# A change to a kernel

A Trainium2 kernel in raw Bass. Each change is traced through the code before it is run; then its result is given, and at the end why.

## The inputs

From the reference program:

~~~python
D_MODEL = 1024
BATCH = 1
SEQ = 512
DEPTH = 2
HEAD_DIM = 64
N_HEADS_A = 6
DILATED_PATTERNS = ((128, 1), (512, 4), (2048, 16))
N_HEADS_B = 6
Q_LORA_RANK = 384
KV_LORA_RANK = 256
QK_NOPE_DIM = 64
QK_ROPE_DIM = 32
V_HEAD_DIM = 64
ROPE_BASE = 10000.0
MLA_Q_BLOCK = 128
N_HEADS_C = 4
GRID_W = 64
NA_ROWS = 8
NA_COLS = 16
NA_COL_BLOCK = 16
NA_COL_SPAN = 32
WIDTH_A = N_HEADS_A * HEAD_DIM
WIDTH_B = N_HEADS_B * V_HEAD_DIM
WIDTH_C = N_HEADS_C * HEAD_DIM
MIX_WIDTH = WIDTH_A + WIDTH_B + WIDTH_C
SPLIT_SIZES = (WIDTH_A, WIDTH_A, WIDTH_A, Q_LORA_RANK, KV_LORA_RANK, QK_ROPE_DIM, WIDTH_C, WIDTH_C, WIDTH_C)
IN_COLS = sum(SPLIT_SIZES)
D_FF = 2816
N_EXPERTS = 8
TOP_K = 2
D_FF_EXPERT = 3584
MOE_BLOCK = 128
RMS_EPS = 1e-6
NEG_INF = -1e30
kernel_name = "hybrid_dilated_mla_neighbourhood_moe_encoder"
_drawn_inputs = setup_inputs
def setup_inputs(seed: int = 0) -> dict:
    key = jax.random.key(seed)
    ks = jax.random.split(key, 24)
    f32 = jnp.float32
    n_dense = (DEPTH + 1) // 2
    n_moe = DEPTH // 2
    res = (2 * DEPTH) ** -0.5
    def normal(k, shape, fan_in, gain=1.0):
        return jax.random.normal(k, shape, f32) * (gain * fan_in ** -0.5)
    def norm_gain(k, shape):
        return 1.0 + 0.02 * jax.random.normal(k, shape, f32)
    return {
        "x": jax.random.normal(ks[0], (BATCH, SEQ, D_MODEL), f32),
        "g_mix": norm_gain(ks[1], (DEPTH, D_MODEL)),
        "w_in": normal(ks[2], (DEPTH, D_MODEL, IN_COLS), D_MODEL),
        "g_q": norm_gain(ks[3], (DEPTH, Q_LORA_RANK)),
        "g_kv": norm_gain(ks[4], (DEPTH, KV_LORA_RANK)),
        "w_uq": normal(ks[5], (DEPTH, Q_LORA_RANK, N_HEADS_B * (QK_NOPE_DIM + QK_ROPE_DIM)), Q_LORA_RANK),
        "w_ukv": normal(ks[6], (DEPTH, KV_LORA_RANK, N_HEADS_B * (QK_NOPE_DIM + V_HEAD_DIM)), KV_LORA_RANK),
        "rpb": 0.1 * jax.random.normal(ks[7], (DEPTH, N_HEADS_C, 2 * NA_ROWS - 1, 2 * NA_COLS - 1), f32),
        "g_out_a": norm_gain(ks[8], (DEPTH, WIDTH_A)),
        "g_out_b": norm_gain(ks[9], (DEPTH, WIDTH_B)),
        "g_out_c": norm_gain(ks[10], (DEPTH, WIDTH_C)),
        "w_o": normal(ks[11], (DEPTH, MIX_WIDTH, D_MODEL), MIX_WIDTH, res),
        "g_ffn": norm_gain(ks[12], (DEPTH, D_MODEL)),
        "w1": normal(ks[13], (n_dense, D_MODEL, D_FF), D_MODEL),
        "w3": normal(ks[14], (n_dense, D_MODEL, D_FF), D_MODEL),
        "w2": normal(ks[15], (n_dense, D_FF, D_MODEL), D_FF, res),
        "w_router": normal(ks[16], (n_moe, D_MODEL, N_EXPERTS), D_MODEL),
        "e_w1": normal(ks[17], (n_moe, N_EXPERTS, D_MODEL, D_FF_EXPERT), D_MODEL),
        "e_w3": normal(ks[18], (n_moe, N_EXPERTS, D_MODEL, D_FF_EXPERT), D_MODEL),
        "e_w2": normal(ks[19], (n_moe, N_EXPERTS, D_FF_EXPERT, D_MODEL), D_FF_EXPERT, res),
        "g_final": norm_gain(ks[20], (D_MODEL,)),
    }
def setup_inputs(seed=0):
    import zlib
    import numpy as np
    out = dict(_drawn_inputs(seed))
    spreads = {}
    factors = {'g_q': 5.59,
     'g_kv': 3.313,
     'g_out_a': 4.992,
     'g_out_b': 4.04,
     'g_out_c': 5.026,
     'g_ffn': 3.173,
     'g_final': 2.965}
    for name, (base, spread) in spreads.items():
        noise = np.random.default_rng([zlib.crc32(name.encode()), seed]).standard_normal(out[name].shape)
        drawn = base * np.exp(spread * noise) if base else spread * noise
        out[name] = __import__('jax').numpy.asarray(drawn.astype(out[name].dtype))
    for name, factor in factors.items():
        out[name] = (out[name] * factor).astype(out[name].dtype)
    return out
~~~

## The kernel

This version passes the check below. Parts that the changes do not touch are left out, as marked.

~~~python
from contextlib import ExitStack
import concourse.bass as bass
from concourse import mybir
F32 = mybir.dt.float32
F32R = mybir.dt.float32r
U32 = mybir.dt.uint32
I32 = mybir.dt.int32
ALU = mybir.AluOpType
ACT = mybir.ActivationFunctionType
AX = mybir.AxisListType
P = 128
SEQ, D, LAYERS = 512, 1024, 2
NT = SEQ // P
ND = D // P
HD = 64
HA, HB, HC = 6, 6, 4
NH = HA + HB + HC
RQ, RKV, ROPE = 384, 256, 32
QKB = HD + ROPE
WA, WB, WC = HA * HD, HB * HD, HC * HD
IN_COLS = 3 * WA + RQ + RKV + ROPE + 3 * WC
COL_QA, COL_KA, COL_VA = 0, WA, 2 * WA
COL_B = 3 * WA
COL_QC = COL_B + RQ + RKV + ROPE
COL_KC, COL_VC = COL_QC + WC, COL_QC + 2 * WC
DB = RQ + RKV + ROPE
DFF = 2816
NE, DFE = 8, 3584
GRID, NAR, NAC = 64, 8, 16
EPS = 1e-6
NEG = -1e30
STRIP = 2 * SEQ - P
UNIT = 2 * P
NU = (2 * SEQ) // UNIT + NE - 1
PADW = 128
RING = 6144
T_ID = 0
T_EPS = T_ID + P
T_COS = T_EPS + 1
T_SIN = T_COS + NT * HB * 16
T_DIST = T_SIN + NT * HB * 16
T_AMASK = T_DIST + STRIP
T_CMASK = T_AMASK + STRIP
T_TRI = T_CMASK + GRID
T_ONES = T_TRI + P
T_UNIT = T_ONES + P
T_E = T_UNIT + NU * NE
T_W = T_E + NE
PAIRS = [("A", 0), ("A", 1), ("A", 2), ("B", 0), ("B", 1), ("B", 2), ("C", 0), ("C", 1)]
STEPS = NH * NT
FT = DFF // P
FE = DFE // P
ARENA = 25472
ROWS = 2 * D
FC = 4
CHUNKS = FE // FC
SLOTS = 7
SLOT = ND * FC * P
PARTS = 3 * CHUNKS
EHS = 4
GIVEN_GU, GIVEN_FREE, GIVEN_Y, GIVEN_TURN = FE, 4, 4, 2
Y_TURNS = {2: (0, 1), 4: (2, 3)}
CLASSES = [128, 132, 136, 140, 144, 148, 152, 156, 160, 168, 176, 184, 192, 208, 224, 256]
HIGH = -(1 << 12)
WS = 3
VS = 3
GROUPS = [(0, WA), (WA, WA + WB), (WA + WB, D)]
CH = DFF // UNIT
SLOPES = [2.0 ** (-8.0 * (h + 1) / HA) for h in range(HA)]
QSCALE = {"A": HD ** -0.5, "B": QKB ** -0.5, "C": HD ** -0.5}
ROT = 6
def front_jobs():
    j = []
    for t in range(NT + 1):
        j += [(("hT", t, i), "AD"[i]) for i in range(2)] if t < NT else []
        j += [(("cb", t - 1, i), "AD"[i]) for i in range(2)] if t else []
    j += [(("v", t, i), "AD"[i]) for t in range(NT) for i in range(2)]
    j += [(("cT", t, i), "AD"[i]) for t in range(NT) for i in range(2)]
    j += [(("qn", t, i), "A") for t in range(NT) for i in range(2)]
    j += [(("kvn", t, i), "D") for t in range(NT) for i in range(2)]
    j += prep_jobs(0)
    j += [(("S", 0), "D"), (("S", 1), "D")]
    for g in range(STEPS):
        if g + 2 < STEPS:
            j.append((("S", g + 2), "X" if PAIRS[(g + 2) // 8][0] == "B" else "D"))
        j.append((("PT", g), "AD"[g % 2]))
        p, k = g // 8, g % 8
        if p + 1 < len(PAIRS):
            j += prep_at(p + 1, k)
    for t in range(NT + 1):
        j += [(("yT", t, i), "AD"[i]) for i in range(2)] if t < NT else []
        j += [(("op", t - 1, 0), "D")] if t else []
    return j
def second_norm_jobs(l):
    j = []
    for t in range(NT + 2):
        j += [(("op", t, 1), "D")] if t < NT else []
        j += [(("h2", t - 1, i), "AD"[i]) for i in range(2)] if 1 <= t <= NT else []
        j += [(("lg", t - 2), "D")] if t >= 2 and l == LAYERS - 1 else []
    return j
def prep_jobs(p):
    if PAIRS[p][0] == "B":
        return [(("qk", p, w, i), "D") for i in range(2) for w in range(2)]
    return [(("qk", p, w), "D") for w in range(2)]
def prep_at(p, k):
    js = prep_jobs(p)
    at = [1, 2, 3, 4] if len(js) == 4 else [1, 3]
    return [js[at.index(k)]] if k in at else []
def dense_jobs():
    j = [((m, f), "AD"[m == "u"]) for f in range(FT) for m in ("g", "u")]
    j += [(("d", i, t), "D") for i in range(2) for t in range(NT)]
    return j
def moe_front_jobs():
    return [(("lt",), "D"), (("rk",), "D")]
def split_order():
    order = [("w", 0), ("w", 1), ("x", 0), ("w", 2), ("x", 1), ("x", 2), ("x", 3)]
    order += [("w", j) for j in range(WS, 2 * FT)] + [("h", 0), ("v", 0), ("v", 1)]
    for f in range(1, FT):
        order += [("h", f), ("v", f + 1)]
    return order + [("v", n) for n in range(FT + 1, 2 * FT)]
SPLITS = split_order()
def split_of(kind, j):
    return SPLITS.index((kind, j))
class Jobs:
    def __init__(self):
        self.at, self.who, self.nth, self.count = {}, [], [], {"A": 0, "D": 0, "X": 0}
        self.exps = 0
        for l in range(LAYERS):
            for name, who in front_jobs() + second_norm_jobs(l) + (dense_jobs() if l == 0 else moe_front_jobs()):
                self.at[(l,) + name] = len(self.who)
                self.who.append(who)
                if who == "X":
                    self.nth.append(l * STEPS + name[1] + 1)
                else:
                    self.count[who] += 1
                    self.nth.append(self.count[who])
        self.n = len(self.who)
    def bank(self, *name):
        return self.at[name] % ROT
    def filled(self, *name):
        return self.at[name] + 1
    def emptied(self, *name):
        return self.nth[self.at[name]]
def trunk(nc, a):
    J = Jobs()
    ctx = ExitStack()
    with ctx:
        def sb(name, cols, dt=F32, rows=P):
            return ctx.enter_context(nc.sbuf_tensor(name, [rows, cols], dt))
        def sem(name):
            return ctx.enter_context(nc.semaphore(name))
        ps = ctx.enter_context(nc.psum_tensor("ps", [P, 8, 512], F32))
# ... lines 153 to 156 left out
        ring = sb("weight_ring", 2 * RING)
# ... lines 158 to 163 left out
        def part(n):
            s = off[0]
            off[0] += n
            assert off[0] <= ARENA, off[0]
            return A0[:, s:s + n]
        lat = part(NT * DB + 5 * SEQ)
        qk = part(2 * 2 * 2 * SEQ)
# ... lines 171 to 185 left out
        ql4 = q_low[:, :].rearrange("p (b h s) -> p b h s", b=2, h=2)
        qkh = qk_high[:, :].rearrange("p (b w h s) -> p b w h s", b=2, w=2, h=2)
        kl4 = k_low[:, :].rearrange("p (b h s) -> p b h s", b=2, h=2)
        cn = lat[:, 0:NT * DB].rearrange("p (t c) -> p t c", t=NT)
        cT = lat[:, NT * DB:].rearrange("p (k s) -> p k s", k=5)
        on = lat[:, 0:NT * D].rearrange("p (t d) -> p t d", t=NT)
# ... lines 192 to 220 left out
        at = (FT + 22) * SEQ
        high = A0[:, at:at + 2 * D].rearrange("p (b k c) -> p b k c", b=2, k=ND)
# ... lines 223 to 236 left out
        at = 4 * D + (SLOTS - 3) * SLOT
# ... lines 238 to 247 left out
        XT = hT[:, 0:ND * UNIT].rearrange("p (k s) -> p k s", k=ND)
        back = A0[:, 0:8 * D].rearrange("p (n d) -> p n d", n=2 * NT)
        used = [0]
        def rt(*shape):
            n = 1
            for d in shape:
                n *= d
            v = gains[:, 2 * D + used[0]:2 * D + used[0] + n]
            used[0] += n
            return v.rearrange("p (a b) -> p a b", a=shape[0]) if len(shape) == 2 else v
# ... lines 258 to 270 left out
        rows_dram = nc.dram_tensor("rows_by_slot", [(NU + 2) * UNIT, D], F32).ap()
        y_dram = nc.dram_tensor("results_by_slot", [(NU + 1) * UNIT, D], F32).ap()
        pad_dram = nc.dram_tensor("padded_bias", [GRID, LAYERS * HC * 15, PADW], F32).ap()
# ... lines 274 to 278 left out
        rpb_in, pad_set, pad_out = sem("position_bias_loaded"), sem("pad_set"), sem("pad_stored")
        filled = sem("banks_filled")
        heads_high = sem("high_parts_of_heads_made")
        emptied = {"A": sem("banks_emptied_by_act"), "D": sem("banks_emptied_by_dve"), "X": sem("exponentials_done")}
        sq_done, rms_ready = sem("square_sums_done"), sem("rms_ready")
        h_ready = sem("normed_rows_ready")
        lat_ready = sem("latents_normed")
        rope_ready = sem("rope_done")
# ... lines 287 to 307 left out
        entries = []
        def wsrc(ap, c0, n):
            return ap[:, c0:c0 + n].rearrange("(k p) c -> p k c", p=P)
        def entry(key, loads, last):
            entries.append((key, loads, last))
        for l in range(LAYERS):
# ... lines 314 to 316 left out
                  (l, "v", NT - 1, 1))
            entry((l, "uq"), [(0, 3, HB * QKB, wsrc(w_uq, 0, HB * QKB)),
                              (3 * HB * QKB, 2, HB * P, wsrc(w_ukv, 0, HB * P))], (l, "kvn", NT - 1, 1))
            entry((l, "qkA"), [(0, 8, 2 * WA, wsrc(w_in, COL_QA, 2 * WA))], (l, "qk", 2, 1))
            entry((l, "qkC"), [(0, 8, 2 * WC, wsrc(w_in, COL_QC, 2 * WC))], (l, "qk", 7, 1))
            for i in range(2):
                entry((l, "o", i), [(0, 8, 512, wsrc(w_o, 512 * i, 512))], (l, "op", NT - 1, i))
            if l == 0:
# ... lines 325 to 337 left out
        for n, e in enumerate(entries):
            loads_to[n % 2] += 16 * len(e[1])
            full_at.append(loads_to[n % 2])
        def wview(key, i=0):
            n = n_of[key]
            o, k, c, _ = entries[n][1][i]
            s = (n % 2) * RING + o
            return ring[:, s:s + k * c].rearrange("p (k c) -> p k c", k=k)
        def layer_gains(l):
            return [(g_mix, a["g_mix"][l]), (g_ffn, a["g_ffn"][l]),
                    (g_out[:, 0:WA], a["g_out_a"][l]), (g_out[:, WA:WA + WB], a["g_out_b"][l]),
                    (g_out[:, WA + WB:], a["g_out_c"][l]), (g_q, a["g_q"][l]), (g_kv, a["g_kv"][l])]
        NG = 7
        block = ctx.enter_context(nc.Block())
        def parts_free(engine, kind, j):
            if kind == "w" and j >= WS:
                engine.wait_ge(filled, J.filled(0, "gu"[(j - WS) % 2], (j - WS) // 2))
            elif kind == "v" and j < VS:
                engine.wait_ge(filled, J.filled(0, "u", FT - 2 if j < 2 else FT - 1))
            elif kind == "v" and j - VS == FT - 1:
                engine.wait_ge(filled, J.filled(0, "d", 0, NT - 1))
            elif kind == "v":
                engine.wait_ge(w2_used, j - VS + 1 - (j - VS >= FT))
        @block.sync
        def _(sp):
# ... lines 363 to 381 left out
            L = LAYERS - 1
            def load_part(e, p):
                c, m = divmod(p, 3)
                if m < 2:
                    src = a[("e_w1", "e_w3")[m]][0][e][:, c * FC * P:(c + 1) * FC * P].rearrange("(k p) c -> p k c", p=P)
                    sp.dma_start(gate_up[p % SLOTS], src).then_inc(slot_in[p % SLOTS], 16)
                else:
                    src = a["e_w2"][0][e][c * FC * P:(c + 1) * FC * P, :].rearrange("(f p) c -> p f c", p=P)
                    sp.dma_start(down[p % SLOTS], src).then_inc(slot_in[p % SLOTS], 16)
            def slot_used(u, p):
                c, m = divmod(p, 3)
                sp.wait_ge(dn_done if m == 2 else gu_filled, u * FE + (c * FC + FC + GIVEN_GU))
# ... lines 394 to 501 left out
        def _(pe):
            pe.wait_ge(ident_in, 16)
            def take(*name):
                n = J.at[name]
                if n >= ROT:
                    pe.wait_ge(emptied[J.who[n - ROT]], J.nth[n - ROT])
                return ps[:, n % ROT, :]
            def arrived(key):
                n = n_of[key]
                pe.wait_ge(loaded[n % 2], full_at[n])
            def emptied_upto(*name):
                pe.wait_ge(emptied[J.who[J.at[name]]], J.emptied(*name))
            def turn(job, srcs):
                b = take(*job)
                for i, s in enumerate(srcs):
                    w = s.shape[1]
                    last = nc.tensor.transpose(b[0:w, i * P:(i + 1) * P], s, ident)
                last.then_inc(filled, 1)
            def rows_times(job, lhsT, w, kt, t, c0, n):
                b = take(*job)
                for k in range(kt):
                    last = nc.tensor.matmul(b[:, 0:n], lhsT[:, k, t * P:(t + 1) * P], w[:, k, c0:c0 + n],
                                            start=(k == 0), stop=(k == kt - 1))
                last.then_inc(filled, 1)
            def cols_times(job, w, c0):
                b = take(*job)
                for k in range(ND):
                    last = nc.tensor.matmul(b[:, :], w[:, k, c0:c0 + P], hT3[:, k, :],
                                            start=(k == 0), stop=(k == ND - 1))
                last.then_inc(filled, 1)
            def parts_made(n):
                pe.wait_ge(low_made, n + 1)
                pe.wait_ge(high_made, n + 1)
            def norm_turn(l, name, t):
                rows = h4 if name == "h2" else mixed
                pe.wait_ge(h_ready, (2 * l + (name == "h2")) * NT + t + 1)
                for i in range(2):
                    turn((l, name, t, i), [rows[:, t, (4 * i + k) * P:(4 * i + k + 1) * P] for k in range(4)])
            def turned_rows_stored(l, name, t):
                emptied_upto(l, name, t, 0)
                emptied_upto(l, name, t, 1)
            def prep(l, name):
                p, w = name[1], name[2]
                kind, pp = PAIRS[p]
                if kind == "B":
                    h = 2 * pp + name[3]
                    src = kvn4 if w else qn4
                    turn((l,) + name, [src[:, t, h, 0:QKB] for t in range(NT)])
                    return
                key = (l, "qk" + kind)
                arrived(key)
                cols_times((l,) + name, wview(key), (WA if kind == "A" else WC) * w + P * pp)
            def logits(t):
                turned_rows_stored(LAYERS - 1, "h2", t)
                b = take(LAYERS - 1, "lg", t)
                for k in range(ND):
                    last = nc.tensor.matmul(b[0:NE, 0:P], wr[:, k, :], hT3[:, k, t * P:(t + 1) * P],
                                            start=(k == 0), stop=(k == ND - 1))
                last.then_inc(filled, 1)
            for l in range(LAYERS):
                wb = wview((l, "b"))
# ... lines 563 to 590 left out
                def scores(g):
# ... lines 592 to 598 left out
                    if kind == "B":
# ... lines 600 to 602 left out
                        nc.tensor.matmul(b[:, :], ql4[0:QKB, p % 2, i, at], k, start=False, stop=False)
                        nc.tensor.matmul(b[:, :], q, k, start=False, stop=True).then_inc(filled, 1)
                        return
                    q = qkh[:, p % 2, 0, i, t * P:(t + 1) * P]
                    nc.tensor.matmul(b[:, :], q, kl4[:, p % 2, i, :], start=True, stop=False)
                    nc.tensor.matmul(b[:, :], q, qkh[:, p % 2, 1, i, :], start=False, stop=True).then_inc(filled, 1)
                scores(0)
                scores(1)
                def weigh(g):
                    h, t = divmod(g, NT)
                    p, i = divmod(h, 2)
                    kind, pp = PAIRS[p]
                    emptied_upto(l, "PT", g)
                    if t == 0 and l * NH + h >= 2:
                        pe.wait_ge(o_out, l * NH + h - 1)
                    ob = ps[:, ROT + h % 2, :]
                    for k in range(NT):
                        if kind == "B":
                            v = kvn4[:, k, 2 * pp + i, HD:160]
                        else:
                            c = P * pp + (WA if kind == "C" else 0)
                            v = vac3[:, k, c:c + P]
                        last = nc.tensor.matmul(ob[:, t * P:t * P + v.shape[1]], pt[:, g % 2, k * P:(k + 1) * P], v,
                                                start=(k == 0), stop=(k == NT - 1))
                    last.then_inc(pv_done, 1)
                for g in range(STEPS):
# ... lines 629 to 632 left out
                    turn((l, "PT", g), [pr[:, g % 3, k * P:(k + 1) * P] for k in range(NT)])
                    if g:
                        weigh(g - 1)
                    if p + 1 < len(PAIRS):
                        for name, _ in prep_at(p + 1, g % 8):
                            if PAIRS[p + 1][0] == "B":
                                pe.wait_ge(rope_ready, l + 1)
                            prep(l, name)
                weigh(STEPS - 1)
                arrived((l, "o", 0))
                for t in range(NT + 1):
                    if t < NT:
# ... lines 645 to 661 left out
                if l == 0:
                    for j in range(2 * FT):
                        b = take(l, "gu"[j % 2], j // 2)
                        parts_made(max(split_of("w", j), split_of("x", NT - 1)))
                        for k in range(ND):
                            for w, xx in ((1, xh3), (0, xl3), (0, xh3)):
                                last = nc.tensor.matmul(b, w5[:, j % WS, w, k, :], xx[:, k, :],
                                                        start=(k == 0 and w == 1), stop=(k == ND - 1 and xx is xh3 and w == 0))
                        last.then_inc(filled, 1)
                    for i in range(2):
                        banks = []
                        def product(f, t):
                            v = v_parts[(i * FT + f) % VS]
                            parts = ((hl3[f], 0), (hh3[:, f, :], 1), (hh3[:, f, :], 0))
                            for n, (h, j) in enumerate(parts):
                                last = nc.tensor.matmul(banks[t], h[:, t * P:(t + 1) * P], v[:, j, :],
                                                        start=(f == 0 and n == 0), stop=(f == FT - 1 and n == 2))
                            return last
# ... lines 680 to 722 left out
            def rows_turned(i):
                for k in range(2):
                    for r in range(2):
                        last = nc.tensor.transpose(ps[:, 6 + i % 2, (2 * k + r) * P:(2 * k + r + 1) * P],
                                                   rows[:, r, (2 * i + k) * P:(2 * i + k + 1) * P], ident)
                last.then_inc(turned, 1)
            def next_rows_turned(u, i):
                pe.wait_ge(rows_in, u * 16 + 16)
                pe.wait_ge(turn_out, u * 8 + (4 + i + 3 + GIVEN_TURN))
                rows_turned(i)
            def results_turned(u, i):
                pe.wait_ge(y_out, u * 4 + GIVEN_Y)
                pe.wait_ge(turn_out, u * 8 + (i + 3 + GIVEN_TURN))
                for r in range(2):
                    for k in range(2):
                        last = nc.tensor.transpose(ps[:, 6 + i % 2, (2 * r + k) * P:(2 * r + k + 1) * P],
                                                   yT[:, 2 * i + k, r * P:(r + 1) * P], ident)
                last.then_inc(turned, 1)
            def part_in(u, p):
                pe.wait_ge(slot_in[p % SLOTS], (u * (PARTS // SLOTS) + (p // SLOTS + 1)) * 16)
            def gate_up_step(u, f, n):
                c, i = divmod(f, FC)
                pe.wait_ge(gu_free, u * FE + (f - 1 + GIVEN_FREE))
                for m in range(2):
                    if i == 0:
                        part_in(u, 3 * c + m)
                    w = gate_up[(3 * c + m) % SLOTS]
                    for k in range(ND):
                        last = nc.tensor.matmul(ps[:, f % 2, m * UNIT:m * UNIT + n], w[:, k, i * P:(i + 1) * P],
                                                XT[:, k, 0:n], start=(k == 0), stop=(k == ND - 1))
                last.then_inc(gu_filled, 1)
# ... lines 754 to 785 left out
            def body_of(n):
                return f"unit_of_up_to_{n}"
# ... lines 788 to 813 left out
        def _(act):
            def bank(*name):
                act.wait_ge(filled, J.filled(*name))
                return ps[:, J.bank(*name), :]
            def copy_out(dst, job, n=512):
                nc.scalar.copy(dst, bank(*job)[:, 0:n]).then_inc(emptied["A"], 1)
            roots = [0, 0]
            def root(n):
                roots[0] += 1
                act.wait_ge(sq_done, roots[0])
                nc.scalar.activation(rms[:, 0:n], ssq[:, 0:n], ACT.Sqrt).then_inc(rms_ready, 1)
            links = [0]
            def square(src, col, scratch=hr[:, 1, :]):
                n = src.shape[1]
                if links[0]:
                    act.wait_ge(act_link, links[0])
                links[0] += 1
                nc.scalar.activation(scratch[:, 0:n], src, ACT.Square, scale=n ** -0.5,
                                     accum_out=ssq[:, col:col + 1]).then_inc(act_link, 1)
            def own_root(c0, c1):
                roots[1] += 1
                act.wait_ge(act_link, links[0])
                nc.scalar.activation(rms[:, c0:c1], ssq[:, c0:c1], ACT.Sqrt, bias=eps).then_inc(rms_ready, 1)
            def x_root(t, *scratch):
                square(x3[:, t, :], t, *scratch)
                own_root(t, t + 1)
            def group(l, i):
                c0, c1 = GROUPS[i]
                act.wait_ge(o_out, l * NH + c1 // HD)
                for t in range(NT):
                    square(on[:, t, c0:c1], 3 * t + i)
            act.wait_ge(ident_in, 16)
            def split(job):
                l, name, t, i = job
                return hT3[:, 4 * i:4 * i + 4, t * P:(t + 1) * P]
            def prep(l, name):
                p, w = name[1], name[2]
                kind, pp = PAIRS[p]
                if kind == "B":
                    b = bank(l, *name)
                    nc.scalar.copy(qkh[0:QKB, p % 2, w, name[3], :], b[0:QKB, :]).then_inc(heads_high, 1)
                    return
                b = bank(l, *name)
                for i in range(2):
                    own = slice(i * HD, (i + 1) * HD)
                    if w == 0:
                        last = nc.scalar.mul(qkh[own, p % 2, 0, i, :], b[own, :], QSCALE[kind])
                    else:
                        for to in (slice(0, HD), slice(HD, P)):
                            last = nc.scalar.copy(qkh[to, p % 2, 1, i, :], b[own, :])
                last.then_inc(heads_high, 1)
            def prep_mine(js, l):
                for name, who in js:
                    prep(l, name)
            def first_norm_turned(l, t):
                if t < NT:
                    copy_out(split((l, "hT", t, 0)), (l, "hT", t, 0))
                if t:
                    copy_out(cn[:, t - 1, 0:RQ], (l, "cb", t - 1, 0), RQ)
            def second_norm_turned(l, t):
                copy_out(split((l, "h2", t, 0)), (l, "h2", t, 0))
                if l == 0:
                    high_part("x", t)
            def high_part(kind, j):
# ... lines 878 to 887 left out
                src = high[:, n % 2] if kind in "xw" else high[:, n % 2].rearrange("p k c -> p (k c)")[:, 0:SEQ]
                nc.scalar.copy(dst, src).then_inc(high_made, 1)
            def expo(l, g):
                h, t = divmod(g, NT)
                act.wait_ge(nmax_ready, l * STEPS + g + 1)
                if l * STEPS + g >= 3:
                    ll, gg = divmod(l * STEPS + g - 3, STEPS)
                    act.wait_ge(filled, J.filled(ll, "PT", gg))
                if t == 0 and l * NH + h >= 2:
                    act.wait_ge(o_out, l * NH + h - 1)
                src = ps[:, J.bank(l, "S", g), :] if PAIRS[h // 2][0] == "B" else sc[:, g % 2, :]
                nc.scalar.activation(pr[:, g % 3, :], src, ACT.Exp, bias=nmx[:, g % 4:g % 4 + 1],
                                     accum_out=ls[:, h % 2, t:t + 1]).then_inc(emptied["X"], 1)
            for l in range(LAYERS):
# ... lines 902 to 918 left out
                        b = bank(l, "qn", t, i)
                        nc.scalar.mul(qn4[:, t, 3 * i:3 * i + 3, :], b[:, 0:3 * QKB], QSCALE["B"])\
                            .then_inc(emptied["A"], 1)
                prep_mine(prep_jobs(0), l)
                expo(l, 0)
                expo(l, 1)
                for g in range(STEPS):
                    if g % 2 == 0:
                        b = bank(l, "PT", g)
                        if l * STEPS + g >= 2:
                            act.wait_ge(pv_done, l * STEPS + g - 1)
                        nc.scalar.copy(pt[:, 0, :], b).then_inc(emptied["A"], 1)
                    if g + 2 < STEPS:
                        expo(l, g + 2)
                    if g // 8 + 1 < len(PAIRS):
                        prep_mine(prep_at(g // 8 + 1, g % 8), l)
                    if g in (HA * NT + 4, (HA + HB) * NT + 4):
                        group(l, 0 if g < (HA + HB) * NT else 1)
                group(l, 2)
# ... lines 938 to 967 left out
            def rows_out(u, i, before):
                act.wait_ge(turned, u * 8 + (before + i + 1))
                nc.scalar.copy(XT[:, 2 * i:2 * i + 2, :], ps[:, 6 + i % 2, :]).then_inc(turn_out, 1)
            def results_out(u, i):
                act.wait_ge(turned, u * 8 + (4 + i + 1))
                if i == 0:
                    act.wait_ge(y_stored, u * 16 + 16)
                nc.scalar.copy(yrow[:, :, 2 * P * i:2 * P * (i + 1)],
                               ps[:, 6 + i % 2, :].rearrange("p (r c) -> p r c", r=2)).then_inc(turn_out, 1)
                if i == 3:
                    act.wait_ge(turn_out, u * 8 + (8 + GIVEN_TURN))
                    act.dma_start(y_dram[bass.ds(u * UNIT, UNIT), :].rearrange("(b p) d -> p b d", p=P), yrow)\
                        .then_inc(y_stored, 16)
# ... lines 981 to 999 left out
        def _(dve):
            links = [0]
            def link(ins):
                links[0] += 1
                ins.then_inc(dve_link, 1)
                dve.wait_ge(dve_link, links[0])
            def bank(*name):
                dve.wait_ge(filled, J.filled(*name))
                return ps[:, J.bank(*name), :]
            def copy_out(dst, job, n=512):
                nc.vector.tensor_copy(dst, bank(*job)[:, 0:n]).then_inc(emptied["D"], 1)
            def square(src, scratch, col, width):
                link(nc.vector.tensor_tensor_reduce(scratch, src, src, 1.0 / width, 0.0, ALU.mult, ALU.add,
                                                    ssq[:, col:col + 1]))
            roots = [0]
            def roots_in(c0, c1):
                roots[0] += 1
                dve.wait_ge(rms_ready, roots[0])
                link(nc.vector.reciprocal(rr[:, c0:c1], rms[:, c0:c1]))
            def inverse(n):
                nc.vector.tensor_scalar(ssq[:, 0:n], ssq[:, 0:n], EPS, None, ALU.add).then_inc(sq_done, 1)
                roots_in(0, n)
            def norm_rows(l, name, gain, ready, between):
                out = h4 if name == "h2" else mixed
                def normed(t):
                    roots_in(t, t + 1)
                    nc.vector.scalar_tensor_tensor(out=out[:, t, :], in0=x3[:, t, :], scalar=rr[:, t:t + 1],
                                                   in1=gain, op0=ALU.mult, op1=ALU.mult).then_inc(h_ready, 1)
                if name == "h2":
                    for t in range(NT + 2):
# ... lines 1030 to 1051 left out
                        if t < NT:
                            copy_out(hT3[:, 4:8, t * P:(t + 1) * P], (l, name, t, 1))
                        between(t - 1)
            def prep_mine(js, l):
                for name, who in js:
                    if who != "D":
                        continue
                    p = name[1]
                    b = bank(l, *name)
                    highs[0] += 1
                    dve.wait_ge(heads_high, highs[0])
                    if PAIRS[p][0] == "B":
                        low = (kl4 if name[2] else ql4)[0:QKB, p % 2, name[3], :]
                        nc.vector.tensor_tensor(low, b[0:QKB, :], qkh[0:QKB, p % 2, name[2], name[3], :], ALU.subtract)\
                            .then_inc(emptied["D"], 1)
                        continue
                    for i in range(2):
                        own = slice(i * HD, (i + 1) * HD)
                        high = qkh[own, p % 2, name[2], i, :]
                        if name[2] == 0:
                            other = slice((1 - i) * HD, (2 - i) * HD)
                            last = nc.vector.scalar_tensor_tensor(out=qkh[other, p % 2, 0, i, :], in0=b[own, :],
                                                                  scalar=QSCALE[PAIRS[p][0]], in1=high,
                                                                  op0=ALU.mult, op1=ALU.subtract)
                        else:
                            for to in (slice(0, HD), slice(HD, P)):
                                last = nc.vector.tensor_tensor(kl4[to, p % 2, i, :], b[own, :], high, ALU.subtract)
                    last.then_inc(emptied["D"], 1)
            highs = [0]
            def row_max(l, g):
                h, t = divmod(g, NT)
                kind = PAIRS[h // 2][0]
                b = bank(l, "S", g)
                if l * STEPS + g >= 4:
                    dve.wait_ge(emptied["X"], l * STEPS + g - 3)
                m = mx[:, g % 4:g % 4 + 1]
                if kind == "B":
                    link(nc.vector.tensor_reduce(m, b, AX.X, ALU.max))
                else:
                    n = h if kind == "A" else h - HB
                    if t == 0:
                        dve.wait_ge(strip_ready, l * (HA + HC) + n + 1)
                    if l * STEPS + g >= 2:
                        dve.wait_ge(emptied["X"], l * STEPS + g - 1)
                    s = SEQ - P - P * t
                    nc.vector.tensor_tensor_reduce(sc[:, g % 2, :], b, st[:, n % 2, s:s + SEQ], 1.0, NEG * 4,
                                                   ALU.add, ALU.max, m).then_inc(emptied["D"], 1)
                    dve.wait_ge(emptied["D"], J.emptied(l, "S", g))
                nc.vector.tensor_scalar(nmx[:, g % 4:g % 4 + 1], m, -1.0, None, ALU.mult).then_inc(nmax_ready, 1)
            def head_out(l, h):
                p, i = divmod(h, 2)
                kind, pp = PAIRS[p]
                dve.wait_ge(emptied["X"], l * STEPS + NT * h + NT)
                link(nc.vector.reciprocal(rl[:, h % 2, :], ls[:, h % 2, :]))
                dve.wait_ge(pv_done, l * STEPS + NT * h + NT)
                c = ROPE if kind == "B" else HD * i
                o = ps[:, ROT + h % 2, :].rearrange("p (t c) -> p t c", t=NT)[:, :, c:c + HD]
                r = rl[:, h % 2, :].unsqueeze(2).to_broadcast([P, NT, HD])
                nc.vector.tensor_tensor(on[:, :, h * HD:(h + 1) * HD], o, r, ALU.mult).then_inc(o_out, 1)
            def rotate(x1, x2, cos, sin, n):
                w = [sc_flat[:, i * 384:i * 384 + n * 16].rearrange("p (n c) -> p n c", c=16) for i in range(2)]
                w += [st_flat[:, i * 384:i * 384 + n * 16].rearrange("p (n c) -> p n c", c=16) for i in range(2)]
                for dst, s, f in ((w[0], x1, cos), (w[1], x2, sin), (w[2], x1, sin), (w[3], x2, cos)):
                    last = nc.vector.tensor_tensor(dst, s, f, ALU.mult)
                link(last)
                nc.vector.tensor_tensor(x1, w[0], w[1], ALU.subtract)
                return nc.vector.tensor_tensor(x2, w[2], w[3], ALU.add)
            sc_flat = soft[:, 5 * SEQ:7 * SEQ]
            st_flat = soft[:, 3 * SEQ:5 * SEQ]
            def add_to_x(l, job, t, i):
                xs = x3[:, t, 512 * i:512 * i + 512]
                nc.vector.tensor_tensor(xs, bank(l, *job), xs, ALU.add).then_inc(emptied["D"], 1)
# ... lines 1124 to 1156 left out
            def attention_added(t):
                add_to_x(l, ("op", t, 1), t, 1)
                if l == 0 and t < WS:
                    low_part("w", t)
            def second_norm_between(t):
                if 1 <= t <= NT:
                    copy_out(hT3[:, 4:8, (t - 1) * P:t * P], (l, "h2", t - 1, 1))
                    if l == 0:
                        low_part("x", t - 1)
                if t >= 2 and l == LAYERS - 1:
                    logits_out(t - 2)
            def logits_out(t):
                V.tensor_copy(logitT[:, t * P:(t + 1) * P], bank(LAYERS - 1, "lg", t)[0:NE, 0:P])\
                    .then_inc(emptied["D"], 1)
            tt, V = nc.vector.tensor_tensor, nc.vector
            for l in range(LAYERS):
                def latent(t):
                    copy_out(cn[:, t, RQ:DB], (l, "cb", t, 1), RKV + ROPE)
# ... lines 1175 to 1188 left out
                for t in range(NT):
# ... lines 1190 to 1192 left out
                    nc.vector.scalar_tensor_tensor(out=kv, in0=kv, scalar=rr[:, NT + t:NT + t + 1],
                                                   in1=g_kv, op0=ALU.mult, op1=ALU.mult).then_inc(lat_ready, 1)
                for t in range(NT):
                    copy_out(vac3[:, t, WA:WA + WC], (l, "v", t, 1), WC)
# ... lines 1197 to 1202 left out
                for t in range(NT):
                    for i in range(2):
                        b = bank(l, "kvn", t, i)[:, 0:3 * P].rearrange("p (h w c) -> p h w c", h=3, w=2)
                        kv = kvn4[:, t, 3 * i:3 * i + 3, :]
                        nc.vector.tensor_copy(kv[:, :, 0:HD], b[:, :, 0, :])
                        nc.vector.tensor_copy(kv[:, :, QKB:160], b[:, :, 1, :]).then_inc(emptied["D"], 1)
                prep_mine(prep_jobs(0), l)
                for t in range(NT):
                    nc.vector.tensor_copy(kvn4[:, t, :, HD:QKB], kr[:, t, :].unsqueeze(1).to_broadcast([P, HB, ROPE]))
                dve.wait_ge(emptied["A"], J.emptied(l, "qn", NT - 1, 1))
                q3 = qn.rearrange("p (n c) -> p n c", c=QKB)
                cosq = tab[:, T_COS:T_SIN].rearrange("p (n c) -> p n c", c=16)
                sinq = tab[:, T_SIN:T_DIST].rearrange("p (n c) -> p n c", c=16)
                rotate(q3[:, :, HD:HD + 16], q3[:, :, HD + 16:QKB], cosq, sinq, NT * HB).then_inc(rope_ready, 1)
                dve.wait_ge(rope_ready, l + 1)
                row_max(l, 0)
                row_max(l, 1)
                for g in range(STEPS):
                    if g + 2 < STEPS:
                        row_max(l, g + 2)
                    if g % 2 == 1:
                        b = bank(l, "PT", g)
                        if l * STEPS + g >= 2:
                            dve.wait_ge(pv_done, l * STEPS + g - 1)
                        nc.vector.tensor_copy(pt[:, 1, :], b).then_inc(emptied["D"], 1)
                    if g % NT == 1 and g > 1:
                        head_out(l, g // NT - 1)
                    if g // 8 + 1 < len(PAIRS):
                        prep_mine(prep_at(g // 8 + 1, g % 8), l)
                head_out(l, NH - 1)
                dve.wait_ge(o_out, (l + 1) * NH)
                roots_in(0, 3 * NT)
# ... lines 1235 to 1246 left out
                if l == 0:
                    nc.vector.memset(small[:, 255:256], 0.0).then_inc(gains_free, 1)
                    for f in range(FT):
                        low_part("w", 2 * f + WS)
# ... lines 1251 to 1286 left out
            V.tensor_copy(tile_cnt, b[:, P:P + NT * NE].rearrange("p (t e) -> p t e", t=NT)).then_inc(emptied["D"], 1)
# ... lines 1288 to 1310 left out
            def over(v):
                return v.unsqueeze(1).to_broadcast([P, NU, NE])
# ... lines 1313 to 1363 left out
    for at, f in ((T_COS, np.cos), (T_SIN, np.sin)):
# ... lines 1365 to 1379 left out
_INS = ["x", "g_mix", "w_in", "g_q", "g_kv", "w_uq", "w_ukv", "rpb", "g_out_a", "g_out_b", "g_out_c", "w_o",
        "g_ffn", "w1", "w3", "w2", "w_router", "e_w1", "e_w3", "e_w2", "g_final"]
def kernel(**inputs):
# ... lines 1383 to 1388 left out
    for name in _INS + ["tables"]:
        v = shape_tables() if name == "tables" else _np.ascontiguousarray(inputs[name])
        arrays[f"in_{name}_dram"] = v
        aps[name] = nc.dram_tensor(f"in_{name}_dram", v.shape, _mybir.dt.from_np(v.dtype), kind="ExternalInput").ap()
    aps["out"] = nc.dram_tensor("out_0_dram", (1, SEQ, D), F32, kind="ExternalOutput").ap()
# ... lines 1394 to 1397 left out
~~~

## The check

Each version is built for the chip and then run in the instruction-level simulator with its race detector on. The run must end, and the outputs must be finite and agree with the reference within bounds. A version can fail by a data race, a semaphore race, a deadlock, NaN or inf, wrong values, a read of memory that it has not written, or a refusal by the build. The simulator fills memory that was never written with NaN and refuses most reads of bytes that still belong to an earlier tile.

## Change 1, to the kernel above

~~~diff
--- before.py
+++ after.py
@@ -100,12 +100,18 @@
     return j
 def prep_jobs(p):
     if PAIRS[p][0] == "B":
-        return [(("qk", p, w, i), "D") for i in range(2) for w in range(2)]
-    return [(("qk", p, w), "D") for w in range(2)]
+        return [(("qk", p, w, i), "Q") for i in range(2) for w in range(2)]
+    return [(("qk", p, w), "Q") for w in (1, 0)]
 def prep_at(p, k):
     js = prep_jobs(p)
     at = [1, 2, 3, 4] if len(js) == 4 else [1, 3]
     return [js[at.index(k)]] if k in at else []
+HIGH_AT = {1: [(1, 0)], 2: [(1, 1)], 3: [(0, 0), (0, 1)]}
+LOW_AT = {1: [(1, 0)], 2: [(1, 1)], 3: [(0, 0)], 4: [(0, 1)]}
+def parts_at(p, k, table):
+    if PAIRS[p][0] == "B":
+        return [name[2:] for name, _ in prep_at(p, k)]
+    return table.get(k, [])
 def dense_jobs():
     j = [((m, f), "AD"[m == "u"]) for f in range(FT) for m in ("g", "u")]
     j += [(("d", i, t), "D") for i in range(2) for t in range(NT)]
@@ -123,7 +129,7 @@
     return SPLITS.index((kind, j))
 class Jobs:
     def __init__(self):
-        self.at, self.who, self.nth, self.count = {}, [], [], {"A": 0, "D": 0, "X": 0}
+        self.at, self.who, self.nth, self.count = {}, [], [], {"A": 0, "D": 0, "X": 0, "Q": 0}
         self.exps = 0
         for l in range(LAYERS):
             for name, who in front_jobs() + second_norm_jobs(l) + (dense_jobs() if l == 0 else moe_front_jobs()):
@@ -279,7 +285,8 @@
         rpb_in, pad_set, pad_out = sem("position_bias_loaded"), sem("pad_set"), sem("pad_stored")
         filled = sem("banks_filled")
         heads_high = sem("high_parts_of_heads_made")
-        emptied = {"A": sem("banks_emptied_by_act"), "D": sem("banks_emptied_by_dve"), "X": sem("exponentials_done")}
+        emptied = {"A": sem("banks_emptied_by_act"), "D": sem("banks_emptied_by_dve"), "X": sem("exponentials_done"),
+                   "Q": sem("head_parts_split")}
         sq_done, rms_ready = sem("square_sums_done"), sem("rms_ready")
         h_ready = sem("normed_rows_ready")
         lat_ready = sem("latents_normed")
@@ -523,12 +530,13 @@
                     last = nc.tensor.matmul(b[:, 0:n], lhsT[:, k, t * P:(t + 1) * P], w[:, k, c0:c0 + n],
                                             start=(k == 0), stop=(k == kt - 1))
                 last.then_inc(filled, 1)
-            def cols_times(job, w, c0):
-                b = take(*job)
-                for k in range(ND):
+            def cols_times(job, w, c0, ks):
+                b = take(*job) if 0 in ks else ps[:, J.bank(*job), :]
+                for k in ks:
                     last = nc.tensor.matmul(b[:, :], w[:, k, c0:c0 + P], hT3[:, k, :],
                                             start=(k == 0), stop=(k == ND - 1))
-                last.then_inc(filled, 1)
+                if ND - 1 in ks:
+                    last.then_inc(filled, 1)
             def parts_made(n):
                 pe.wait_ge(low_made, n + 1)
                 pe.wait_ge(high_made, n + 1)
@@ -540,7 +548,7 @@
             def turned_rows_stored(l, name, t):
                 emptied_upto(l, name, t, 0)
                 emptied_upto(l, name, t, 1)
-            def prep(l, name):
+            def prep(l, name, ks=range(ND)):
                 p, w = name[1], name[2]
                 kind, pp = PAIRS[p]
                 if kind == "B":
@@ -550,7 +558,7 @@
                     return
                 key = (l, "qk" + kind)
                 arrived(key)
-                cols_times((l,) + name, wview(key), (WA if kind == "A" else WC) * w + P * pp)
+                cols_times((l,) + name, wview(key), (WA if kind == "A" else WC) * w + P * pp, ks)
             def logits(t):
                 turned_rows_stored(LAYERS - 1, "h2", t)
                 b = take(LAYERS - 1, "lg", t)
@@ -633,11 +641,15 @@
                     turn((l, "PT", g), [pr[:, g % 3, k * P:(k + 1) * P] for k in range(NT)])
                     if g:
                         weigh(g - 1)
-                    if p + 1 < len(PAIRS):
+                    if p + 1 < len(PAIRS) and PAIRS[p + 1][0] == "B":
                         for name, _ in prep_at(p + 1, g % 8):
-                            if PAIRS[p + 1][0] == "B":
-                                pe.wait_ge(rope_ready, l + 1)
+                            pe.wait_ge(rope_ready, l + 1)
                             prep(l, name)
+                    elif p + 1 < len(PAIRS):
+                        for name, _ in prep_at(p + 1, g % 8 + 1):
+                            prep(l, name, range(0, ND // 2))
+                        for name, _ in prep_at(p + 1, g % 8):
+                            prep(l, name, range(ND // 2, ND))
                 weigh(STEPS - 1)
                 arrived((l, "o", 0))
                 for t in range(NT + 1):
@@ -846,25 +858,23 @@
             def split(job):
                 l, name, t, i = job
                 return hT3[:, 4 * i:4 * i + 4, t * P:(t + 1) * P]
-            def prep(l, name):
-                p, w = name[1], name[2]
-                kind, pp = PAIRS[p]
-                if kind == "B":
-                    b = bank(l, *name)
-                    nc.scalar.copy(qkh[0:QKB, p % 2, w, name[3], :], b[0:QKB, :]).then_inc(heads_high, 1)
-                    return
-                b = bank(l, *name)
-                for i in range(2):
-                    own = slice(i * HD, (i + 1) * HD)
-                    if w == 0:
-                        last = nc.scalar.mul(qkh[own, p % 2, 0, i, :], b[own, :], QSCALE[kind])
-                    else:
-                        for to in (slice(0, HD), slice(HD, P)):
-                            last = nc.scalar.copy(qkh[to, p % 2, 1, i, :], b[own, :])
+            def high_of_head(l, p, w, i):
+                own = slice(i * HD, (i + 1) * HD)
+                if PAIRS[p][0] == "B":
+                    b = bank(l, "qk", p, w, i)
+                    last = nc.scalar.copy(qkh[0:QKB, p % 2, w, i, :], b[0:QKB, :])
+                elif w == 0:
+                    b = bank(l, "qk", p, w)
+                    last = nc.scalar.mul(qkh[own, p % 2, 0, i, :], b[own, :], QSCALE[PAIRS[p][0]])
+                else:
+                    b = bank(l, "qk", p, w)
+                    for to in (slice(0, HD), slice(HD, P)):
+                        last = nc.scalar.copy(qkh[to, p % 2, 1, i, :], b[own, :])
                 last.then_inc(heads_high, 1)
-            def prep_mine(js, l):
-                for name, who in js:
-                    prep(l, name)
+            def prep_high(l, p, ks):
+                for k in ks:
+                    for w, i in parts_at(p, k, HIGH_AT):
+                        high_of_head(l, p, w, i)
             def first_norm_turned(l, t):
                 if t < NT:
                     copy_out(split((l, "hT", t, 0)), (l, "hT", t, 0))
@@ -919,7 +929,7 @@
                         b = bank(l, "qn", t, i)
                         nc.scalar.mul(qn4[:, t, 3 * i:3 * i + 3, :], b[:, 0:3 * QKB], QSCALE["B"])\
                             .then_inc(emptied["A"], 1)
-                prep_mine(prep_jobs(0), l)
+                prep_high(l, 0, range(8))
                 expo(l, 0)
                 expo(l, 1)
                 for g in range(STEPS):
@@ -931,7 +941,7 @@
                     if g + 2 < STEPS:
                         expo(l, g + 2)
                     if g // 8 + 1 < len(PAIRS):
-                        prep_mine(prep_at(g // 8 + 1, g % 8), l)
+                        prep_high(l, g // 8 + 1, [g % 8])
                     if g in (HA * NT + 4, (HA + HB) * NT + 4):
                         group(l, 0 if g < (HA + HB) * NT else 1)
                 group(l, 2)
@@ -1052,31 +1062,31 @@
                         if t < NT:
                             copy_out(hT3[:, 4:8, t * P:(t + 1) * P], (l, name, t, 1))
                         between(t - 1)
-            def prep_mine(js, l):
-                for name, who in js:
-                    if who != "D":
-                        continue
-                    p = name[1]
-                    b = bank(l, *name)
-                    highs[0] += 1
-                    dve.wait_ge(heads_high, highs[0])
-                    if PAIRS[p][0] == "B":
-                        low = (kl4 if name[2] else ql4)[0:QKB, p % 2, name[3], :]
-                        nc.vector.tensor_tensor(low, b[0:QKB, :], qkh[0:QKB, p % 2, name[2], name[3], :], ALU.subtract)\
-                            .then_inc(emptied["D"], 1)
-                        continue
-                    for i in range(2):
-                        own = slice(i * HD, (i + 1) * HD)
-                        high = qkh[own, p % 2, name[2], i, :]
-                        if name[2] == 0:
-                            other = slice((1 - i) * HD, (2 - i) * HD)
-                            last = nc.vector.scalar_tensor_tensor(out=qkh[other, p % 2, 0, i, :], in0=b[own, :],
-                                                                  scalar=QSCALE[PAIRS[p][0]], in1=high,
-                                                                  op0=ALU.mult, op1=ALU.subtract)
-                        else:
-                            for to in (slice(0, HD), slice(HD, P)):
-                                last = nc.vector.tensor_tensor(kl4[to, p % 2, i, :], b[own, :], high, ALU.subtract)
-                    last.then_inc(emptied["D"], 1)
+            def low_of_head(l, p, w, i):
+                highs[0] += 1
+                dve.wait_ge(heads_high, highs[0])
+                own, other = slice(i * HD, (i + 1) * HD), slice((1 - i) * HD, (2 - i) * HD)
+                if PAIRS[p][0] == "B":
+                    b = bank(l, "qk", p, w, i)
+                    low = (kl4 if w else ql4)[0:QKB, p % 2, i, :]
+                    nc.vector.tensor_tensor(low, b[0:QKB, :], qkh[0:QKB, p % 2, w, i, :], ALU.subtract)\
+                        .then_inc(emptied["Q"], 1)
+                    return
+                b = bank(l, "qk", p, w)
+                high = qkh[own, p % 2, w, i, :]
+                if w == 0:
+                    last = nc.vector.scalar_tensor_tensor(out=qkh[other, p % 2, 0, i, :], in0=b[own, :],
+                                                          scalar=QSCALE[PAIRS[p][0]], in1=high,
+                                                          op0=ALU.mult, op1=ALU.subtract)
+                else:
+                    for to in (slice(0, HD), slice(HD, P)):
+                        last = nc.vector.tensor_tensor(kl4[to, p % 2, i, :], b[own, :], high, ALU.subtract)
+                if i:
+                    last.then_inc(emptied["Q"], 1)
+            def prep_low(l, p, ks):
+                for k in ks:
+                    for w, i in parts_at(p, k, LOW_AT):
+                        low_of_head(l, p, w, i)
             highs = [0]
             def row_max(l, g):
                 h, t = divmod(g, NT)
@@ -1206,7 +1216,7 @@
                         kv = kvn4[:, t, 3 * i:3 * i + 3, :]
                         nc.vector.tensor_copy(kv[:, :, 0:HD], b[:, :, 0, :])
                         nc.vector.tensor_copy(kv[:, :, QKB:160], b[:, :, 1, :]).then_inc(emptied["D"], 1)
-                prep_mine(prep_jobs(0), l)
+                prep_low(l, 0, range(8))
                 for t in range(NT):
                     nc.vector.tensor_copy(kvn4[:, t, :, HD:QKB], kr[:, t, :].unsqueeze(1).to_broadcast([P, HB, ROPE]))
                 dve.wait_ge(emptied["A"], J.emptied(l, "qn", NT - 1, 1))
@@ -1225,10 +1235,10 @@
                         if l * STEPS + g >= 2:
                             dve.wait_ge(pv_done, l * STEPS + g - 1)
                         nc.vector.tensor_copy(pt[:, 1, :], b).then_inc(emptied["D"], 1)
-                    if g % NT == 1 and g > 1:
+                    if g % NT == 2 and g > 2:
                         head_out(l, g // NT - 1)
                     if g // 8 + 1 < len(PAIRS):
-                        prep_mine(prep_at(g // 8 + 1, g % 8), l)
+                        prep_low(l, g // 8 + 1, [g % 8])
                 head_out(l, NH - 1)
                 dve.wait_ge(o_out, (l + 1) * NH)
                 roots_in(0, 3 * NT)
~~~

### Trace

1. Hunks in order.
- `prep_jobs`: the emptier letter of "qk" jobs becomes "Q", and A/C pairs now list w in the order (1, 0), not 0 then 1. New tables `HIGH_AT` and `LOW_AT`, and `parts_at`.
- `Jobs.count` gains "Q"; `emptied` gains semaphore "head_parts_split".
- `cols_times` takes `ks`: `take` only if 0 is in ks, the increment of `filled` only if 7 is in ks. `prep` passes ks.
- PE step loop: A/C products are split, k 0..3 one step early and k 4..7 at the job's own step.
- ACT: `high_of_head`/`prep_high`, one `heads_high` increment per (w, i).
- DVE: `low_of_head`/`prep_low`, with "Q" incremented per B part and after i=1 for A/C. `head_out` moves from g%4==1 to g%4==2.

2. Does the split product keep `filled` in job order? For an A/C next pair the list at k=0 is S(g+2), PT(g); at k=1 it is S, PT, qk w=1; at k=3 it is S, PT, qk w=0. On PE at k=0 the first half comes last and increments nothing. At k=1 come S, PT, weigh, then `range(ND // 2, ND)` with the increment. That is job order. At k=2 the first half of w=0 runs, at k=3 the second. At k=7, `prep_at(p+1, 8)` is empty. Closed.

3. Is the bank free at the early `take`? Let n be the qk w=1 job of pair 1 in layer 0. The jobs before it are PT1 n-1, S3 n-2, PT0 n-3, S2 n-4, S1 n-5, S0 n-6. PE at g=0 waits for S0, which DVE's `row_max(l, 0)` empties before the step loop. For a later pair n-6 is S(g+1) of the issuing step, emptied one DVE step earlier. For w=0 at k=2, n-6 is PT(1), copied by DVE at g=1 without any later PE work. The correction for later pairs (n-5 is a PT of the previous step there) changes nothing in the result. The six-bank window keeps the open bank from other jobs: the next user is six jobs on and waits for "Q". The accumulation starts at k=0 with `start=True`, and nothing else writes that bank meanwhile.

4. Do the "Q" counts match? Per A/C pair the job order is w=1, w=0; `LOW_AT` gives (1,0), (1,1) with an increment, then (0,0), (0,1) with an increment. Two each, in order. For B, `name[2:]` is (w, i), one increment each. "D" loses these jobs in `Jobs` and in DVE alike. Six jobs after w=1 is S(6) at PE step k=4; DVE finishes (1,1) at k=2. Six jobs after w=0 is PT(6) at k=6; (0,1) ends at k=4. No cycle.

5. Do the ACT and DVE parts pair up? `heads_high` rises in the order (1,0), (1,1), (0,0), (0,1); `highs[0]` waits on the same order, each high at the same or an earlier k. While ACT makes (0,1) from bank partitions 64-127, DVE may do (0,0) from partitions 0-63. The Trainium skill's PSUM page says different quadrants of one bank may be accessed together. Writes: ACT writes qkh[64:128, .., 0, 1], DVE writes qkh[64:128, .., 0, 0], so they are disjoint. For (1,0) against (1,1), i differs in both `qkh` and `kl4`. The old write to the shared buffer of two pairs ago is followed by scores that precede the `filled` increment on PE, so overwriting is ordered.

6. Does the later `head_out` stall anything? Head h is now output at DVE step 4h+6. ACT's `expo` of step 4h+8, at its iteration 4h+6, waits for that. DVE reaches `head_out` there after `row_max(4h+8)`, which needs expo 4h+6, issued by ACT at iteration 4h+4. PE's `weigh` of head h+2 waits at iteration 4h+9. `group` 0 at g=28 needs six heads; head 5 leaves at 26. At the end g=62 gives head 14, and the trailing call gives head 15. Closed.

7. Who else names a qk job now that w is reversed? The ring entries do, and they are unchanged: `entry((l, "qkA"), [(0, 8, 2 * WA, ...)], (l, "qk", 2, 1))` and `entry((l, "qkC"), ..., (l, "qk", 7, 1))`. The third argument is called `last`, the job after which the ring half may be refilled. Previously w=1 was the last product using those weights. Now, by `[(("qk", p, w), "Q") for w in (1, 0)]`, the last is (l, "qk", 2, 0).

8. Follow the release. `J.filled(l, "qk", 2, 1)` is reached on PE in the k=1 step of pair 1 (g=9). The w=0 product of pair 2 comes afterwards: k 0..3 at g=10 and k 4..7 at g=11. It reads `wview(key)` at columns c0 = 0 + 128·2 = 256..383 of each 768-wide row.

9. What refills that half? `wview` places entry n at `(n % 2) * RING`. After qkA come qkC, then ("o", 0), which has the same parity. It loads 8·512 = 4096 columns from offset 0. The w=0 reads for k=0..4 lie at 256, 1024, 1792, 2560, 3328 plus 128 each, all inside 0..4095. So the write of `w_o` and these reads hit the same bytes.

10. Is there another order? The refill's wait is in omitted sync lines, which take the entry's stored `last`; its exact form is not visible. Nothing else printed holds ("o", 0) back: the qkC load before it on the queue releases on (l, "kvn", NT-1, 1), far earlier. The moves of PE by g=10 and g=11 wait on nothing from that DMA until `arrived((l, "o", 0))` after all steps. The DMA is free to run once w=1 is counted, while PE still reads the ring. The same holds for qkC with (l, "qk", 7, 1) and ("o", 1): w=0 of pair 7 reads columns 128..255 of 512-wide rows, all within the overwritten 4096.

11. Remaining places. The `scores` wait on head parts and the PE call for pair 0 lie in omitted lines and are not judged. hT3 outlives the products, since the next writes there follow later PE jobs. The added ACT and DVE operands are the earlier slices with the same engines and start partitions.

12. Weighing: slots, counts and the PSUM banks hold. The fault is the stale release job: the DMA of `w_o` is expected to be ordered only after pair 2's w=1 product, leaving the w=0 matmuls unordered against it. With the race detector on, this should be reported in layer 0 before the wrong query products reach the output. The forecast is a data race on the weight ring.

Verdict before the run: it fails with a data race (chance of passing: 8 in 100).

### Result

The version failed with a data race.

~~~text
RaceCondition: Single-core race (core 0)
WRITE(weight_ring) without proper synchronization with prior op READ(weight_ring) which is PE instruction #371, but this WRITE is only synchronized with PE instructions through #360. The current op is SDMA packets on HWDGE queue of SP (qSPDynamicHW) engines 0,1,2,3,4,5,6,7,8,9,10,11,12,13,14,15 (#14 on engine 0).
Prior Instruction I-1063 :  PE Matmult wait:S[banks_emptied_by_dve]>=41 out=[dt.float32@ps_set+512:[[4096, 128], [1, 512]]] in=[dt.float32@hT_set:[[4096, 128], [1, 512]], dt.float32@weight_ring_set+6400:[[12288, 128], [1, 128]]] start_tensor_calc=True stop_tensor_calc=False tile_size=(128, 128) tile_position=(0, 0) 
Current Instruction I-78 :  SP DMACopy wait:S[banks_filled]>=75 out=[dt.float32@weight_ring_set+6144:[[12288, 128], [512, 8], [1, 512]]] in=[dt.float32@in_w_o_dram_set:[[1024, 128], [131072, 8], [1, 512]]] queue=qSPDynamicHW mode=Copy oob_is_err=True cce_op=AluOpType.bypass single_packet=False ant_dge_precooked=True  update:S[ring_loaded_1]+=16
~~~

## Trying a fix

Steps 7 to 10 found it: `banks_filled` 75 is the filled count of (0, "qk", 2, 1), while PE #371 reads column 6400 = 6144 + 256 for pair 2's w=0. Both entries need the w=0 job as `last`; qkC has the same slip.

~~~diff
--- before.py
+++ after.py
@@ -325,6 +325,6 @@
             entry((l, "uq"), [(0, 3, HB * QKB, wsrc(w_uq, 0, HB * QKB)),
                               (3 * HB * QKB, 2, HB * P, wsrc(w_ukv, 0, HB * P))], (l, "kvn", NT - 1, 1))
-            entry((l, "qkA"), [(0, 8, 2 * WA, wsrc(w_in, COL_QA, 2 * WA))], (l, "qk", 2, 1))
-            entry((l, "qkC"), [(0, 8, 2 * WC, wsrc(w_in, COL_QC, 2 * WC))], (l, "qk", 7, 1))
+            entry((l, "qkA"), [(0, 8, 2 * WA, wsrc(w_in, COL_QA, 2 * WA))], (l, "qk", 2, 0))
+            entry((l, "qkC"), [(0, 8, 2 * WC, wsrc(w_in, COL_QC, 2 * WC))], (l, "qk", 7, 0))
             for i in range(2):
                 entry((l, "o", i), [(0, 8, 512, wsrc(w_o, 512 * i, 512))], (l, "op", NT - 1, i))
~~~

The first `w_o` load should now wait for 80 filled banks, a count that PE raises after the last k of pair 2's w=0 product; the pair 7 release moves likewise. Neither product waits for those loads, so no cycle appears. The remaining risk is a left-out line, chiefly the wait in `scores`: if it names only w=1 as a pair's last part, a second race on the head parts would show. A pass is more likely. Chance of passing: 77 in 100.

The patched version passed the check.

The pass confirms the race is gone. The patch cures the fault: both refills wait for the real last reader, at the step of the original kernel, and every split of the change stays. The qkC hunk closes a release that no run reported and none tested alone. The forecast's worry about `scores` guessed at left-out lines, and no second race showed. The patched version was not run on a chip.

## Why change 1 failed

The deciding rule is in the code: a ring half may be refilled only after its last reader is counted, and the entry's third argument names that reader. Before the change, w=1 was the later product of each A or C pair, so the stored jobs were right. A chip could be harmed: the Trainium skill's architecture page calls unsynchronised access to the same memory a real hazard, and `w_o` bytes could reach the query products.

The trace in hindsight. The trace's forecast was right. Steps 7 to 9 decided it: the release job, the w=0 reads at g=10 and g=11, and the overlap, all recounted.

Two details are too broad. Step 3's "emptied one DVE step earlier" fails for pair 6: there S(41) is a B score, and its bank is freed through `emptied["X"]` by ACT's `expo` of step 41, issued at ACT iteration 39, which is still early enough. Step 6's need for expo 4h+6 holds for A and C scores, while `row_max` of a B score itself waits only for expo 4h+4.

Step 10 rested on left-out sync lines; the message's wait shows that the first `w_o` load takes the stored job. Its second fault, qkC with ("o", 1), was not reported, and the patched version does not have it. The passing run found no fault in the slots, banks and "Q" counts.

To carry over. When a change alters the order of jobs that share a loaded buffer, check every place that names one of them as the last reader, and recount the release value against the new order.
